# A change to a kernel

A Trainium2 kernel in Tile. Each change is traced through the code before it is run; then its result is given, and at the end why.

## The inputs

From the reference program:

~~~python
D_MODEL = 1024
BATCH = 1
SEQ = 512
DEPTH = 1
N_MIXERS = 4
QBLOCK = 128
NORM_EPS = 1e-6
NEG_BIG = -1e30
F32 = jnp.float32
DA_HEADS = 8
DA_HEAD_DIM = 64
DA_IN_WIDTH = 3 * DA_HEADS * 2 * DA_HEAD_DIM
NSA_HEADS = 16
NSA_KV_GROUPS = 2
NSA_HEAD_DIM = 64
NSA_QBLOCK = 64
CMP_BLOCK = 32
CMP_STRIDE = 16
CMP_HIDDEN = 256
SEL_BLOCK = 64
N_SELECT = 8
WINDOW = 512
NSA_IN_WIDTH = NSA_HEADS * NSA_HEAD_DIM + 6 * NSA_KV_GROUPS * NSA_HEAD_DIM + 3 * NSA_HEADS
GDN_HEADS = 8
GDN_HEAD_DIM = 128
GDN_CHUNK = 64
GDN_IN_WIDTH = 4 * GDN_HEADS * GDN_HEAD_DIM + 2 * GDN_HEADS
CONV_WIDTH = 4
LRU_WIDTH = D_MODEL
LRU_BLOCKS = 4
LRU_C = 8.0
N_GROUPS = 4
EXPERTS_PER_GROUP = 4
N_EXPERTS = N_GROUPS * EXPERTS_PER_GROUP
TOP_K_IN_GROUP = 2
D_EXPERT = 512
CTX_LEN = 256
GRID_W = 64
F_WIDTH = D_MODEL // 2
F_GROUPS = 4
F_GROUP_DIM = F_WIDTH // F_GROUPS
HEAD_DIM = 64
NA_WIDTH = D_MODEL - F_WIDTH
NA_HEADS = NA_WIDTH // HEAD_DIM
MIX_WIDTH = F_WIDTH + NA_WIDTH
WIN_ROWS_MAX = 8
def setup_inputs(seed=0):
    out = dict(first_inputs(seed))
    for name, value in second_inputs(seed + 1).items():
        if name != "x":
            out[name + "_2"] = value
    return out
def setup_inputs(seed=0):
    import zlib
    import numpy as np
    out = dict(_drawn_inputs(seed))
    spreads = {}
    factors = {'norm_ffn': 2.993,
     'da_q_norm': 4.668,
     'da_k_norm': 3.983,
     'da_lambda_q1': 2.874,
     'da_lambda_k2': 7.724,
     'da_subln': 3.412,
     'moe_b_group': 4.564,
     'moe_b_router': 8.0,
     'ctx_2': 2.855,
     'norm_g_2': 7.559,
     'b_ada_2': 3.702,
     'q_norm_g_2': 8.0,
     'k_norm_g_2': 8.0,
     'rel_bias_2': 40.174}
    for name, (base, spread) in spreads.items():
        noise = np.random.default_rng([zlib.crc32(name.encode()), seed]).standard_normal(out[name].shape)
        drawn = base * np.exp(spread * noise) if base else spread * noise
        out[name] = jnp.asarray(drawn.astype(out[name].dtype))
    for name, factor in factors.items():
        out[name] = (out[name] * factor).astype(out[name].dtype)
    return out
~~~

## The kernel

This version passes the check below. Parts that the changes do not touch are left out, as marked.

~~~python
import math
from contextlib import ExitStack
import numpy as np
import concourse.bass as bass
import concourse.tile as tile
from concourse import mybir
from concourse._compat import with_exitstack
F16 = mybir.dt.float16
F32 = mybir.dt.float32
I32 = mybir.dt.int32
AF = mybir.ActivationFunctionType
ALU = mybir.AluOpType
AX = mybir.AxisListType
PSUM = bass.MemoryType.PSUM
DRAM = bass.MemoryType.DRAM
P = 128
T = 512
D = 1024
NT = 4
KD = 8
EPS = 1e-6
NEG = -1e30
SW = 256.0
NE = 16
CAP = 96
NHALF = 257
def _table(items):
    t, n = {}, 0
    for name, w in items:
        t[name] = (n, n + w)
        n += w
    return t, n
COLS, NSMALL = _table((("qg", 1), ("kg", 1), ("subln", 1), ("q2g", 1), ("k2g", 1), ("g2", 8), ("cx", 8), ("cc", 8),
                       ("bada", 24), ("lam", 256), ("rb", 20), ("wr", 160), ("gffn", 8)))
CC, NCST = _table((("ident", 128), ("tri", 128), ("iota", CAP), ("tokid", 4), ("g16", NE), ("e96", NE), ("sel", 2),
                   ("hs", 8)))
MASTER0 = 256.0
def _consts():
    c = np.zeros((P, NCST), np.float32)
    def put(name, a):
        c[:, CC[name][0]:CC[name][1]] = np.broadcast_to(np.asarray(a, np.float32), (P, CC[name][1] - CC[name][0]))
    p = np.arange(P)[:, None]
    m = np.arange(512)[None, :] - 384 - p
    master = np.where(m > 0, NEG, MASTER0 * m).astype(np.float32)
    masks = np.zeros((P, 3, 256), np.float32)
    cc = np.arange(P) // 8
    kcw = np.arange(256) // 8
    for v, t in enumerate((0, 1, 3)):
        qc = 16 * t + cc[:, None]
        kc = 16 * t - 8 + kcw[None, :]
        cs = np.clip(qc - 8, 0, 48)
        ok = (kc >= cs) & (kc < cs + 16) & (kc >= 0) & (kc < 64)
        masks[:, v] = np.where(ok, 0.0, NEG)
    put("ident", np.eye(P))
    put("tri", p < np.arange(P)[None, :])
    put("iota", np.arange(CAP) - 4096)
    put("tokid", p + 128 * np.arange(4)[None, :])
    put("g16", np.arange(NE))
    put("e96", np.arange(NE) * CAP)
    put("sel", p % 32 == np.arange(2)[None, :])
    put("hs", 2.0 ** -np.arange(1, 9) / MASTER0)
    i = np.arange(256)
    half = (i % 4) * 64 + i // 4
    ls = np.append(half, 256)
    ang = 2 * np.pi * ((half[:, None] * ls[None, :]) % T) / T
    cs = np.concatenate([np.cos(ang), -np.sin(ang[:, :256])], 1)
    cs = cs.reshape(2, P, 513).transpose(1, 0, 2).reshape(P, 1026)
    nyq = np.cos(np.pi * ls)[None, :]
    d = np.arange(P)
    ang = 2 * np.pi * ((d[:, None] * d[None, :]) % P) / P
    cs128 = np.concatenate([np.cos(ang), np.sin(ang)], 1)
    f = np.float32
    return {"cst": c, "master": master, "mask": masks.reshape(P, 768), "dft": cs.astype(f), "nyq": nyq.astype(f),
            "dfg": cs128.astype(f)}
def _window(rel):
    q = np.arange(P)
    k = np.arange(256)
    dr = k[None, :] % 8 - q[:, None] % 8 + 7
    dc = np.clip(k[None, :] // 8 - 8 - q[:, None] // 8, -15, 15) + 15
    return rel[:, dr, dc].transpose(1, 0, 2).reshape(P, 8 * 256)
@with_exitstack
def block_kernel(ctx: ExitStack, tc: tile.TileContext, a, out, dbg=None):
    nc = tc.nc
    const = ctx.enter_context(tc.tile_pool(name="const", bufs=1))
    big = ctx.enter_context(tc.tile_pool(name="big", bufs=1))
    wk = ctx.enter_context(tc.tile_pool(name="wk", bufs=1))
    tiny = ctx.enter_context(tc.tile_pool(name="tiny", bufs=3))
    psm = ctx.enter_context(tc.tile_pool(name="psm", bufs=4, space=PSUM))
    pst = ctx.enter_context(tc.tile_pool(name="pst", bufs=2, space=PSUM))
    pss = ctx.enter_context(tc.tile_pool(name="pss", bufs=2, space=PSUM))
    dram = ctx.enter_context(tc.tile_pool(name="dram", bufs=1, space=DRAM))
    def bank(kind, name):
        return {"mm": psm, "tp": pst, "sc": pss}[kind].tile([P, 512], F32, tag=kind, name=name)
    def slot(name):
        return big.tile([P, 4096], F32, tag="slot", bufs=6, name=name)
    def xslot(name):
        return big.tile([P, 4096], F32, tag="x", name=name)
    def w4(name, dt=F32):
        t = wk.tile([P, D], F32, tag="w4", bufs=5, name=name)
        return t if dt == F32 else t.bitcast(dt)
    def w2(name):
        return wk.tile([P, 512], F32, tag="w2", bufs=5, name=name)
    def sqt(name):
        return wk.tile([P, 512], F32, tag="sq", bufs=2, name=name)
    def h15(name):
        return wk.tile([P, 768], F16, tag="h15", bufs=5, name=name)
    def mm(o, lhsT, rhs, start, stop):
        nc.tensor.matmul(o, lhsT=lhsT, rhs=rhs, start=start, stop=stop)
    def mm3(o, lh, ll, rh, rl, first, last):
        mm(o, lh, rh, first, False)
        mm(o, lh, rl, False, False)
        mm(o, ll, rh, False, last)
    def stt(o, in0, sc, in1, op0=ALU.mult, op1=ALU.add):
        return nc.vector.scalar_tensor_tensor(o, in0, sc, in1, op0=op0, op1=op1)
    def hilo(h, l, src, scale=1.0):
        nc.scalar.activation(h, src, AF.Copy, scale=scale)
        if isinstance(scale, float) and scale == 1.0:
            return nc.vector.tensor_tensor(l, src, h, op=ALU.subtract)
        return stt(l, src, scale, h, op1=ALU.subtract)
    x_in = xslot("x_in").rearrange("p (t d) -> p t d", t=NT)
    cst = const.tile([P, NCST], F32, name="cst")
    gmixB = w4("gmixB")
    sm = const.tile([P, NSMALL], F32, name="sm")
    nc.sync.dma_start(x_in[:, 0, :], a["x"][0:P, :])
    nc.sync.dma_start(gmixB, a["norm_mix"].partition_broadcast(P))
    nc.sync.dma_start(cst, a["cst"])
    for t in range(1, NT):
        nc.sync.dma_start(x_in[:, t, :], a["x"][t * P:(t + 1) * P, :])
    def S(name, i=0, n=1):
        lo = COLS[name][0]
        return sm[:, lo + i:lo + i + n]
    def K(name, i=0, n=None):
        lo, hi = CC[name]
        return cst[:, lo + i:(hi if n is None else lo + i + n)]
    ident = K("ident")
    mhalf = const.tile([P, 8], F32, name="mhalf")
    nc.gpsimd.memset(mhalf, -0.5)
    def load(src, name, width=4096, parts=1, q=None):
        t = slot(name)
        v = t[:, :width].rearrange("p (k n) -> p k n", k=src.shape[1])
        n = src.shape[1] // parts
        for i in range(parts):
            (q or nc.sync).dma_start(v[:, i * n:(i + 1) * n], src[:, i * n:(i + 1) * n])
        return t
    def cols(w, c):
        return w[:, c * 512:(c + 1) * 512].rearrange("(k p) n -> p k n", p=P)
    def rsqrt(ss, n, mult, eps, name):
        u = tiny.tile([P, n], F32, tag=f"rs{n}", name=name + "u")
        nc.vector.tensor_scalar(u, ss, mult, eps, op0=ALU.mult, op1=ALU.add)
        r = tiny.tile([P, n], F32, tag=f"rr{n}", name=name + "r")
        nc.gpsimd.tensor_tensor(r, u, mhalf[:, :n], op=ALU.pow)
        return r
    def row_rstd(src, name):
        ss = tiny.tile([P, 1], F32, tag="ss", name=name + "ss")
        junk = sqt(name + "j").bitcast(F16)
        nc.scalar.activation(junk, src, AF.Square, accum_out=ss)
        return rsqrt(ss, 1, 1.0 / D, EPS, name)
    def transpose_to(o, in_, n=P):
        nc.tensor.transpose(o, in_, ident[:n, :n])
    def flip_rows(src, h, l, t, nm, scale):
        for g in range(2):
            pt = bank("tp", f"{nm}{t}{g}")
            for k in range(4):
                transpose_to(pt[:, k * P:(k + 1) * P], src[:, (g * 4 + k) * P:(g * 4 + k + 1) * P])
            o = (slice(None), slice(g * 4, g * 4 + 4), slice(t * P, (t + 1) * P))
            hilo(h[o], l[o], pt.rearrange("p (k t) -> p k t", k=4), scale)
    class Fill:
        def __init__(self, gen, total):
            self.gen, self.total, self.done, self.live = gen, total, 0, True
        def step(self, n=1):
            for _ in range(n):
                if self.live:
                    try:
                        next(self.gen)
                        self.done += 1
                    except StopIteration:
                        self.live = False
        def upto(self, frac):
            while self.live and self.done < frac * self.total:
                self.step()
        def drain(self):
            while self.live:
                self.step()
    def run_all(*gens):
        for g in gens:
            for _ in g:
                pass
    class Weights:
        def __init__(self, src, name, scale=SW, parts=1, pieces=4, width=4096, dst=None, q=None):
            self.r = load(src, name, width, parts, q)
            self.s = dst
            self.name, self.scale, self.pieces, self.width, self.i = name, scale, pieces, width, 0
        def piece(self, n=1):
            for _ in range(n):
                if self.i == self.pieces:
                    return
                if self.s is None:
                    self.s = big.tile([P, 2, 4096], F16, tag="spl", bufs=2, name=self.name + "s")
                w = self.width // self.pieces
                c = slice(self.i * w, (self.i + 1) * w)
                hilo(self.s[:, 0, c], self.s[:, 1, c], self.r[:, c], self.scale)
                self.i += 1
        @property
        def w(self):
            self.piece(self.pieces)
            v = self.s.rearrange("p v (k n) -> p v k n", n=512)
            return v[:, 0], v[:, 1]
    DQ = 1.0 / (64.0 * SW)
    def heads_norm(ps, o, name, desc):
        sq = sqt(name + "sq")
        nc.scalar.activation(sq, ps, AF.Square)
        ss = tiny.tile([P, 8], F32, tag="ss8", name=name + "ss8")
        nc.vector.reduce_sum(ss, sq.rearrange("p (h d) -> p h d", d=64), axis=AX.X)
        r = rsqrt(ss, 8, 1.0 / 64, EPS / (desc * desc), name)
        nc.vector.tensor_tensor(o.rearrange("p (h d) -> p h d", d=64), ps.rearrange("p (h d) -> p h d", d=64),
                                r[:, :, None].to_broadcast([P, 8, 64]), op=ALU.mult)
    def pairs_T(nats, gain, th, tl, name):
        n = len(nats) * P
        for j in range(4):
            pt = bank("tp", f"{name}p{j}")
            for t, nat in enumerate(nats):
                transpose_to(pt[:, t * P:(t + 1) * P], nat[:, j * P:(j + 1) * P])
            hilo(th[:, j, :n], tl[:, j, :n], pt[:, :n], gain(j))
            yield
    def project(ah, al, t, w, name, kk=range(KD), every=KD):
        ps = bank("mm", name)
        s = slice(t * P, (t + 1) * P)
        for i, k in enumerate(kk):
            mm3(ps, ah[:, k, s], al[:, k, s], w[0][:, k, :], w[1][:, k, :], k == kk[0], k == kk[-1])
            if i % every == every - 1 and k != kk[-1]:
                yield
        return ps
    def proj_heads(ah, al, n, w, gain, th, tl, desc, nm, nxt, every, late):
        nats = []
        for t in range(n):
            if t % 2 == 0:
                pair = w4(f"{nm}nat{t}")
            nat = pair[:, (t % 2) * 512:(t % 2) * 512 + 512]
            ps = yield from project(ah, al, t, w.w, f"{nm}{t}", every=every)
            if t == 0 and late:
                yield from late.pop()
            heads_norm(ps, nat, f"{nm}{t}", desc)
            if nxt:
                nxt.piece(-(-4 // n))
            nats.append(nat)
            yield
        late.append(pairs_T(nats, gain, th, tl, nm))
    def proj_plain(ah, al, n, w, evac, nm, nxt, every, late):
        for t in range(n):
            ps = yield from project(ah, al, t, w.w, f"{nm}{t}", every=every)
            if t == 0 and late:
                yield from late.pop()
            evac(t, ps)
            if nxt:
                nxt.piece(-(-4 // n))
            yield
    hT = slot("hT").bitcast(F16).rearrange("p (v k t) -> p v k t", v=2, k=KD)
    hTh, hTl = hT[:, 0], hT[:, 1]
    W = {}
    W["q0"] = Weights(cols(a["da_w_in"], 0), "wq0", parts=4)
    nc.sync.dma_start(sm, a["small"])
    W["k0"] = Weights(cols(a["da_w_in"], 2), "wk0")
    for t in range(NT):
        r = row_rstd(x_in[:, t, :], f"n{t}")
        stt(x_in[:, t, :], x_in[:, t, :], r, gmixB, op1=ALU.mult)
        if t > 0:
            flip_rows(x_in[:, t - 1, :], hTh, hTl, t - 1, "hp", 64.0)
        if t == 2:
            W["q0"].piece(2)
    flip_rows(x_in[:, NT - 1, :], hTh, hTl, NT - 1, "hp", 64.0)
    W["q0"].piece(2)
    lp = const.tile([P, 2], F32, name="lp")
    lj = const.tile([P, 64], F32, name="lj")
    for i in range(2):
        nc.vector.tensor_tensor_reduce(out=lj, in0=S("lam", 128 * i, 64), in1=S("lam", 128 * i + 64, 64), scale=1.0,
                                       scalar=0.0, op0=ALU.mult, op1=ALU.add, accum_out=lp[:, i:i + 1])
    le = const.tile([P, 2], F32, name="le")
    nc.scalar.activation(le, lp, AF.Exp)
    lam = const.tile([P, 1], F32, name="lam")
    lt = const.tile([P, 1], F32, name="lt")
    nc.vector.tensor_sub(lt, le[:, 0:1], le[:, 1:2])
    nc.vector.tensor_scalar(lam, lt, 0.2, -1.0, op0=ALU.add, op1=ALU.mult)
    gq = const.tile([P, 8], F32, name="gq")
    gk = const.tile([P, 8], F32, name="gk")
    for h in range(8):
        up = -((2 - h) // 2)
        nc.vector.tensor_scalar_mul(gq[:, h:h + 1], S("qg"), 16.0 * 2.0 ** up)
        nc.vector.tensor_scalar_mul(gk[:, h:h + 1], S("kg"), 16.0 * 2.0 ** (h - 2 - up))
    g2 = const.tile([P, 2], F32, name="g2s")
    nc.vector.tensor_scalar_mul(g2, S("q2g", 0, 2), 16.0)
    wog = const.tile([P, 1], F32, name="wog")
    nc.vector.tensor_scalar_mul(wog, S("subln"), 0.8 * SW)
    tri = const.tile([P, P], F16, name="tri")
    nc.vector.tensor_copy(tri, K("tri"))
    ones = const.tile([P, P], F16, name="ones")
    nc.gpsimd.memset(ones, 1.0)
    tokid = const.tile([P, 4], F16, name="tokid")
    nc.vector.tensor_copy(tokid, K("tokid"))
    misc = const.tile([P, 1152], F32, tag="misc", name="misc_a")
    master = misc[:, :512]
    nc.gpsimd.dma_start(master, a["master"])
    wrg = const.tile([P, KD, 20], F32, name="wrg")
    nc.vector.tensor_tensor(wrg, S("wr", 0, 160).rearrange("p (k n) -> p k n", k=KD),
                            S("gffn", 0, 8)[:, :, None].to_broadcast([P, KD, 20]), op=ALU.mult)
    vx = xslot("v01").bitcast(F16).rearrange("p (f v t n) -> p f v t n", f=2, v=2, t=NT)
    QK = [None, None]
    def proj_qkv(hf, every, nxt):
        late = []
        qk = QK[hf]
        vh, vl = vx[:, hf, 0], vx[:, hf, 1]
        W[f"v{hf}"] = Weights(cols(a["da_w_in"], 4 + hf), f"wv{hf}")
        yield from proj_heads(hTh, hTl, NT, W[f"q{hf}"], lambda j: gq[:, hf * 4 + j:hf * 4 + j + 1], qk[:, 0], qk[:, 1], DQ,
                              f"q{hf}", W[f"k{hf}"], every, late)
        if hf == 0:
            W["q1"] = Weights(cols(a["da_w_in"], 1), "wq1")
        yield from proj_heads(hTh, hTl, NT, W[f"k{hf}"], lambda j: gk[:, hf * 4 + j:hf * 4 + j + 1], qk[:, 2], qk[:, 3], DQ,
                              f"k{hf}", W[f"v{hf}"], every, late)
        if hf == 0:
            W["k1"] = Weights(cols(a["da_w_in"], 3), "wk1")
        def evac(t, ps):
            hilo(vh[:, t, :], vl[:, t, :], ps, 1.0 / SW)
        yield from proj_plain(hTh, hTl, NT, W[f"v{hf}"], evac, f"v{hf}", nxt, every, late)
    def qkslot(hf):
        QK[hf] = slot(f"qk{hf}").bitcast(F16).rearrange("p (v j t) -> p v j t", v=4, j=4)
    def attention(hf, fill):
        qh, ql, kh, kl = (QK[hf][:, i] for i in range(4))
        vh, vl = vx[:, hf, 0], vx[:, hf, 1]
        steps = [(h, i) for h in range(4) for i in range(NT)]
        st = {}
        pos = {}
        sums_h = {}
        def scores(h, i):
            n = P * (i + 1)
            nm = f"{hf * 4 + h}{i}"
            pscs = [bank("sc", f"s{nm}{c}") for c in range(2)]
            for step in range(3):
                for c in range(2):
                    r = slice(c * 64, c * 64 + 64)
                    A = (qh, qh, ql)[step]
                    B = (kh, kl, kh)[step]
                    mm(pscs[c][:, :n], A[r, h, i * P:(i + 1) * P], B[r, h, :n], step == 0, step == 2)
            st[h, i] = pscs
        def soft1(h, i):
# ... lines 344 to 347 left out
            if i == 0:
                sums_h[h] = tiny.tile([P, 2, 4], F32, tag="sums", name="sums" + nm)
            sums = sums_h[h]
            pex = []
            for c, ps in enumerate(st[h, i]):
                z = w2(f"z{nm}{c}")
                mx = tiny.tile([P, 1], F32, tag="mx", name=f"mx{nm}{c}")
                nc.vector.tensor_tensor_reduce(out=z[:, :n], in0=ps[:, :n], in1=master[:, 384 - P * i:],
                                               scale=1.0, scalar=-3e38, op0=ALU.add, op1=ALU.max, accum_out=mx)
                nmx = tiny.tile([P, 1], F32, tag="nmx", name=f"nmx{nm}{c}")
# ... lines 358 to 361 left out
        def soft2(h, i):
            n = P * (i + 1)
            nm = f"{hf * 4 + h}{i}"
            pex, sums = st[h, i], sums_h[h]
            rho = tiny.tile([P, 1], F32, tag="rho", name="rho" + nm)
            nc.vector.reciprocal(rho, sums[:, 1, i:i + 1])
            nc.vector.tensor_scalar(rho, rho, sums[:, 0, i:i + 1], lam, op0=ALU.mult, op1=ALU.mult)
            stt(pex[0][:, :n], pex[1][:, :n], rho, pex[0][:, :n])
            st[h, i] = pex[0]
        def flip(h, i):
            n = P * (i + 1)
            nm = f"{hf * 4 + h}{i}"
            pd = st[h, i]
            pt = bank("tp", "pt" + nm)
            for b in range(i + 1):
                transpose_to(pt[:, b * P:(b + 1) * P], pd[:, b * P:(b + 1) * P])
            pth, ptl = h15("pth" + nm), h15("ptl" + nm)
            hilo(pth[:, :n], ptl[:, :n], pt[:, :n], 256.0)
            st[h, i] = (pth, ptl)
        def values(h, i):
            if i == 0:
                pos[h] = bank("mm", f"o{hf * 4 + h}")
            pth, ptl = st.pop((h, i))
            hs = slice(h * P, (h + 1) * P)
            for b in range(i + 1):
                bs = slice(b * P, (b + 1) * P)
                mm3(pos[h][:, i * P:(i + 1) * P], pth[:, bs], ptl[:, bs], vh[:, b, hs], vl[:, b, hs], b == 0, b == i)
        def norm_o(h):
# ... lines 390 to 393 left out
            ss = tiny.tile([P, 4], F32, tag="oss", name=f"oss{head}")
            nc.vector.reduce_sum(ss, sq.rearrange("p (h d) -> p h d", d=P), axis=AX.X)
            ep = tiny.tile([P, 4], F32, tag="oep", name=f"oep{head}")
# ... lines 397 to 401 left out
        def scale_o(h):
            head = hf * 4 + h
            po, r = pos[h]
            on = w2(f"on{head}")
            nc.vector.tensor_tensor(on.rearrange("p (h d) -> p h d", d=P), po.rearrange("p (h d) -> p h d", d=P),
                                    r[:, :, None].to_broadcast([P, 4, P]), op=ALU.mult)
            pos[h] = on
        def flip_o(h):
            head = hf * 4 + h
            on = pos.pop(h)
            pt = bank("tp", f"ot{head}")
            for i in range(NT):
                transpose_to(pt[:, i * P:(i + 1) * P], on[:, i * P:(i + 1) * P])
            hilo(oTh[:, head, :].rearrange("p (c r) -> p c r", r=8), oTl[:, head, :].rearrange("p (c r) -> p c r", r=8),
                 pt.rearrange("p (r c) -> p c r", r=8))
# ... lines 417 to 439 left out
    qkslot(1)
    oT = slot("oT").bitcast(F16).rearrange("p (v k t) -> p v k t", v=2, k=KD)
    oTh, oTl = oT[:, 0], oT[:, 1]
    W["q1"].piece(4)
    attention(0, Fill(proj_qkv(1, 2, None), 56))
    csil = const.tile([P, KD, 32], F32, name="csil")
# ... lines 446 to 448 left out
    mod = const.tile([P, 24, 2], F32, name="mod")
    aff = const.tile([P, 2, KD], F32, name="aff")
    def modulation(n):
        r = load(cols(a["w_ada"], n), f"ada{n}").rearrange("p (k n) -> p k n", k=KD)
        yield
        ps = bank("mm", f"adap{n}")
# ... lines 455 to 469 left out
    XP = slot("XP").rearrange("p (t d) -> p t d", t=NT)
    cnT = const.tile([P, 4096], F16, tag="late", name="cnT")
    cnh, cnl = (cnT[:, i * 2048:(i + 1) * 2048].rearrange("p (k t) -> p k t", k=KD) for i in range(2))
    def out_rows(t, c, half):
        ps = bank("sc" if half and c else "mm", f"y{half}{t}{c}")
        s = slice(t * P, (t + 1) * P)
        cs = slice(c * 512, (c + 1) * 512)
        wh, wl = (v.rearrange("p (k c) n -> p k c n", c=2) for v in ws[half].w)
        for k in range(4):
            mm3(ps, oTh[:, half * 4 + k, s], oTl[:, half * 4 + k, s], wh[:, k, c, :], wl[:, k, c, :], k == 0, k == 3)
            if half == 0 and k == 1:
                yield
        stt(XP[:, t, cs], ps, 1.0 / (64.0 * SW), XP[:, t, cs])
        yield
# ... lines 484 to 502 left out
    def spread(col, o, nm):
        for c in range(2):
            ps = bank("mm", f"{nm}{c}")
            for q in range(4):
                mm(ps[:, q * P:(q + 1) * P], col(c * 4 + q).to_broadcast([P, P]), ident, True, True)
            nc.scalar.activation(o[:, c * 512:(c + 1) * 512], ps, AF.Copy)
            yield
    def wout(i):
        return Weights(a["da_w_out"][i * 512:(i + 1) * 512].rearrange("(k p) n -> p k n", p=P), f"wo{i}", wog)
    EW = []
    def eload():
        n = len(EW)
        if n < 3 * NE:
            e, j = divmod(n, 3)
            nm = ("w_gate", "w_up", "w_down")[j]
            EW.append(Weights(a[nm][e].rearrange("(k p) n -> p k n", p=P), f"{nm}{e}", dst=sdown if j == 2 else None))
    def behind():
        ada = {n: modulation(n) for n in range(6)}
# ... lines 521 to 543 left out
    attention(1, Fill(behind(), 44))
    sdown = xslot("sdown").bitcast(F16).rearrange("p (v n) -> p v n", v=2)
    gainB = w4("gainB")
    nc.gpsimd.dma_start(gainB, a["norm_ffn"].partition_broadcast(P))
    xs_d = dram.tile([T, D], F32, name="xs_d")
    y_d = dram.tile([NE * CAP, D], F32, name="y_d")
# ... lines 550 to 552 left out
    def row_norm(t):
        rs[t] = row_rstd(XP[:, t, :], f"m{t}")
    def scaled_rows(t):
        xs = w4(f"xs{t}")
        stt(xs, XP[:, t, :], rs[t], gainB, op1=ALU.mult)
        nc.gpsimd.dma_start(xs_d[t * P:(t + 1) * P, :], xs)
    def flip_x(t, g):
        if g == 0:
            xTs[t] = w4(f"xT{t}").rearrange("p (k t) -> p k t", k=KD)
        pt = bank("tp", f"xTp{t}{g}")
        for k in range(4):
            transpose_to(pt[:, k * P:(k + 1) * P], XP[:, t, (g * 4 + k) * P:(g * 4 + k + 1) * P])
        o, i = xTs[t][:, g * 4:g * 4 + 4, :], pt.rearrange("p (k t) -> p k t", k=4)
        if g == 0:
            nc.scalar.activation(o, i, AF.Copy)
        else:
            nc.vector.tensor_copy(o, i)
    def logits(t):
        for k in range(KD):
            mm(lgp[:, t * 20:(t + 1) * 20], xTs[t][:, k, :], wrg[:, k, :], k == 0, k == KD - 1)
# ... lines 573 to 594 left out
    mk = const.tile([P, 1152], F32, tag="misc", name="misc_m")
    off = [0]
    def t3(shape, dt=F32):
        n = int(np.prod(shape))
        v = mk[:, off[0]:off[0] + n]
        off[0] += n
        if dt != F32:
            v = v.bitcast(dt)[:, :n]
        if len(shape) > 1:
            names = "abcd"[:len(shape)]
            v = v.rearrange(f"p ({' '.join(names)}) -> p {' '.join(names)}", **{c: s for c, s in zip(names, shape)})
        return v
# ... lines 607 to 609 left out
    def biased(t):
        stt(lg[:, t, :], lgp[:, t * 20:(t + 1) * 20], rs[t], S("rb", 0, 20))
# ... lines 612 to 625 left out
    def first_max(v, n, oh):
        m = t3([4])
        nc.vector.reduce_max(m, v, axis=AX.X)
        nc.vector.tensor_tensor(oh, v, m[:, :, None].to_broadcast([P, 4, n]), op=ALU.is_ge)
        stt(oh, oh, -64.0, K("g16", 0, n)[:, None, :].to_broadcast([P, 4, n]))
        i = t3([4])
        nc.vector.tensor_reduce(i, oh, axis=AX.X, op=ALU.min)
        nc.vector.tensor_tensor(oh, oh, i[:, :, None].to_broadcast([P, 4, n]), op=ALU.is_equal)
        return m, oh
# ... lines 635 to 640 left out
    OH = t3([2, 4, NE])
# ... lines 642 to 644 left out
    m2, o2 = first_max(les2, NE, OH[:, 1])
    A16 = t3([4, NE], F16)
    nc.vector.tensor_tensor(A16, o1, o2, op=ALU.add)
    pk = bank("sc", "pk")
# ... lines 649 to 660 left out
    def slots_of(e):
        se = h15(f"se{e}")[:, :4 * CAP].rearrange("p (t c) -> p t c", t=4)
        nc.vector.tensor_tensor(se, rkm[:, :, e:e + 1].to_broadcast([P, 4, CAP]),
                                K("iota")[:, None, :].to_broadcast([P, 4, CAP]), op=ALU.is_equal)
        pi = bank("tp", f"pi{e}")
        for t in range(NT):
            mm(pi[:CAP, :1], se[:, t, :], tokid[:, t:t + 1], t == 0, t == NT - 1)
        return nc.vector.tensor_copy(ix[:CAP, e:e + 1], pi[:CAP, :1])
    DG = 1.0 / (64.0 * SW)
    HS = 16.0
    W4 = 4 * CAP
    xgs, ht, psg = {}, {}, {}
    def gather(e):
        xg = w4(f"xg{e}")
        nc.gpsimd.indirect_dma_start(out=xg[:CAP, :], out_offset=None, in_=xs_d[:, :],
                                     in_offset=bass.IndirectOffsetOnAxis(ap=ix[:CAP, e:e + 1], axis=0))
        xgs[e] = xg
    def flip_tokens(e):
        xg = xgs[e]
        h, l = h15(f"xgh{e}"), h15(f"xgl{e}")
        for g in range(2):
            pt = bank("tp", f"xgp{e}{g}")
            for k in range(4):
                transpose_to(pt[:, k * CAP:(k + 1) * CAP], xg[:CAP, (g * 4 + k) * P:(g * 4 + k + 1) * P], CAP)
            last = hilo(h[:, g * W4:(g + 1) * W4], l[:, g * W4:(g + 1) * W4], pt[:, :W4], 64.0)
        xgs[e] = [v.rearrange("p (k t) -> p k t", k=KD) for v in (h, l)]
        return last
# ... lines 688 to 701 left out
    def silu(e):
        sg = w2(f"sg{e}")
        nc.scalar.activation(sg[:, :W4], psg[e, 0][:, :W4], AF.Silu, scale=DG)
        ht[e] = sg
    def gated(e):
        sg = ht[e]
        stt(sg[:, :W4], psg[e, 1][:, :W4], DG * HS, sg[:, :W4], op1=ALU.mult)
        hx = h15(f"hx{e}")
        hilo(hx[:, :W4], hx[:, W4:], sg[:, :W4])
        ht[e] = hx
# ... lines 712 to 768 left out
    for e in range(NE):
# ... lines 770 to 778 left out
        else:
            W["k"] = Weights(cols(a["w_in"], 3), "bk")
            W["v"] = Weights(cols(a["w_in"], 4), "bv")
        nxt = EW[3 * e + 3] if e + 1 < NE else None
        if e > 0:
# ... lines 784 to 792 left out
    with tc.If(most > CAP):
# ... lines 794 to 798 left out
        y2_d = dram.tile([CAP, D], F32, name="y2_d")
        rr, rw, ri, xix = t3([4]), t3([4]), t3([4], I32), t3([1], I32)
        with tc.For_i(1, (T + CAP - 1) // CAP, 1):
            nc.vector.tensor_scalar(rj, rj, -float(CAP), None, op0=ALU.add)
            with tc.For_i(0, NE, 1) as e:
# ... lines 804 to 820 left out
                for j, nm in enumerate(("w_gate", "w_up")):
                    r = slot("x" + nm).rearrange("p (k n) -> p k n", k=KD)
                    nc.sync.dma_start(r, a[nm][bass.ds(e, 1)].rearrange("o (k p) n -> p (o k) n", p=P))
                    ps = bank("mm", f"xgu{j}")
# ... lines 825 to 830 left out
                nc.vector.tensor_tensor(sg[:, :W4], pgu[1][:, :W4], sg[:, :W4], op=ALU.mult)
                r = slot("xw_down").rearrange("p (k n) -> p k n", k=4)
                nc.sync.dma_start(r, a["w_down"][bass.ds(e, 1)].rearrange("o (k p) n -> p (o k) n", p=P))
                y = w4("xy")
# ... lines 835 to 850 left out
                for v in (rj, w16):
                    nc.vector.tensor_copy(tmp, v)
                    nc.vector.tensor_copy(v[:, :, :NE - 1], tmp[:, :, 1:])
                    nc.vector.tensor_copy(v[:, :, NE - 1:], tmp[:, :, :1])
    yg = [slot(f"yg{i}").rearrange("p (t d) -> p t d", t=NT) for i in range(2)]
    def fetch(t):
        for j in range(2):
            nc.gpsimd.indirect_dma_start(out=yg[j][:, t, :], out_offset=None, in_=y_d[:, :],
                                         in_offset=bass.IndirectOffsetOnAxis(ap=posi[:, j, t:t + 1], axis=0))
    def combined(t):
        for j in range(2):
            stt(XP[:, t, :], yg[j][:, t, :], wmain[:, j, t:t + 1], XP[:, t, :])
    if dbg == "x2":
# ... lines 864 to 869 left out
        return
    kvc = slot("kvc")
    kvc16 = kvc[:, :2048].bitcast(F16)
    kch, kcl = (kvc16[:, i * 1024:(i + 1) * 1024].rearrange("p (j t) -> p j t", j=4) for i in range(2))
    vch, vcl = (kvc16[:, 2048 + i * 1024:2048 + (i + 1) * 1024].rearrange("p (t n) -> p t n", t=2) for i in range(2))
    AB = [w4(f"AB{i}") for i in range(2)]
    xnT = slot("xnT").bitcast(F16).rearrange("p (v k t) -> p v k t", v=2, k=KD)
    xh, xl = xnT[:, 0], xnT[:, 1]
    xr = {}
    rr = {}
    def row_scale(t):
        rr[t] = row_rstd(XP[:, t, :], f"xn{t}")
    def row_affine(t):
        x = w4(f"xr{t}")
        stt(x, XP[:, t, :], rr[t], AB[0], op1=ALU.mult)
        nc.gpsimd.tensor_tensor(x, x, AB[1], op=ALU.add)
        xr[t] = x
    def row_flip(t):
        flip_rows(xr[t], xh, xl, t, "xnp", 16.0)
    def evac_vc(t, ps):
        hilo(vch[:, t, :], vcl[:, t, :], ps, 1.0 / SW)
    late = []
    cps = {}
    def project_c(nm, t):
        ps = bank("mm", f"{nm}{t}")
        w = W[nm[0]].w
        s = slice(t * P, (t + 1) * P)
        for k in range(KD):
            mm3(ps, cnh[:, k, s], cnl[:, k, s], w[0][:, k, :], w[1][:, k, :], k == 0, k == KD - 1)
        cps[nm, t] = ps
    def load_bias(j):
        nb = lc[:, 1024:1536]
        nc.gpsimd.dma_start(nb, a["nbias"][:, j * 512:(j + 1) * 512])
        nc.gpsimd.tensor_scalar(nb, nb, 2048.0, None, op0=ALU.mult)
    late = []
    with tc.manual_schedule():
        gated(NE - 1)
        W["k"].piece(1)
        down(NE - 1, W["k"])
        W["k"].piece(1)
        for t in range(NT):
            fetch(t)
        W["v"].piece(2)
        run_all(spread(lambda k: aff[:, 0, k:k + 1], AB[0], "aB"))
        W["v"].piece(1)
        run_all(spread(lambda k: mod[:, k, 0:1], AB[1], "bB"))
        W["v"].piece(1)
        project_c("kc", 0)
        project_c("kc", 1)
        project_c("vc", 0)
        combined(0)
        row_scale(0)
        combined(1)
        row_affine(0)
        row_scale(1)
        combined(2)
        row_affine(1)
        row_flip(0)
        row_scale(2)
        evac_vc(0, cps["vc", 0])
        project_c("vc", 1)
        combined(3)
        row_scale(3)
        W["q"] = Weights(cols(a["w_in"], 2), "bq", q=nc.scalar)
        row_affine(2)
        row_flip(1)
        evac_vc(1, cps["vc", 1])
        row_affine(3)
        cnat = w4("kcnat")
        heads_norm(cps["kc", 0], cnat[:, :512], "kc0", D2)
        row_flip(2)
        heads_norm(cps["kc", 1], cnat[:, 512:], "kc1", D2)
        row_flip(3)
        maskb = const.tile([P, 1152], F32, tag="misc", name="misc_b")
        mask = maskb[:, :768]
        nc.sync.dma_start(mask, a["mask"])
        lc = const.tile([P, 2048], F32, tag="late", name="late_b")
        nbm = [lc[:, i * 512:(i + 1) * 512] for i in range(2)]
        for t in nbm:
            nc.gpsimd.memset(t[:, 256:], 0.0)
        load_bias(0)
    late.append(pairs_T([cnat[:, :512], cnat[:, 512:]], lambda j: g2[:, 1:2], kch, kcl, "kc"))
    qkx = slot("qkx").bitcast(F16).rearrange("p (v j t) -> p v j t", v=4, j=4)
    qxh, qxl, kxh, kxl = (qkx[:, i] for i in range(4))
    run_all(proj_heads(xh, xl, NT, W["k"], lambda j: g2[:, 1:2], kxh, kxl, D2, "kx", None, KD, late))
    W["ng"] = Weights(cols(a["w_in"], 5), "ngw")
    ngv = slot("ngv")
    ng = ngv[:, :2048].rearrange("p (t n) -> p t n", t=NT)
    vx16 = ngv[:, 2048:].bitcast(F16).rearrange("p (v t n) -> p v t n", v=2, t=NT)
    vxh, vxl = vx16[:, 0], vx16[:, 1]
    VT = [[(0, 448, 64), (64, 0, 64)]] + [[(0, 64 + 128 * i, 128)] for i in range(3)]
    for b in range(4):
        ps = bank("mm", f"vx{b}")
        vw = W["v"].w
        for k in range(KD):
            for o, s0, n in VT[b]:
                s = slice(s0, s0 + n)
                mm3(ps[o:o + n, :], xh[:, k, s], xl[:, k, s], vw[0][:, k, :], vw[1][:, k, :], k == 0, k == KD - 1)
        if b == 0:
            run_all(late.pop())
        hilo(vxh[:, b, :], vxl[:, b, :], ps, 1.0 / SW)
        W["q"].piece()
    W["f"] = Weights(cols(a["w_in"], 0), "bf")
    run_all(proj_heads(xh, xl, NT, W["q"], lambda j: g2[:, 0:1], qxh, qxl, D2, "qx", W["ng"], KD, late))
    for t in range(NT):
        s = slice(t * P, (t + 1) * P)
        ps = bank("mm", f"ng{t}")
        gw = W["ng"].w
        for k in range(KD):
            mm3(ps, xh[:, k, s], xl[:, k, s], gw[0][:, k, :], gw[1][:, k, :], k == 0, k == KD - 1)
        if t == 0:
            run_all(late.pop())
        W["f"].piece()
        nc.scalar.activation(ng[:, t, :], ps, AF.Silu, scale=D2)
    cT = xslot("cT").bitcast(F16).rearrange("p (v k t) -> p v k t", v=2, k=KD)
    cTh, cTl = cT[:, 0], cT[:, 1]
    dfg = lc[:, 1536:1792].bitcast(F16).rearrange("p (v n) -> p v n", v=2)
    yT = kvc[:, 2048:].bitcast(F16).rearrange("p (v g t) -> p v g t", v=2, g=4)
    SC = 1.0 / 65536.0
    def fourier():
        dft = w2("dft")[:, :256]
        nc.gpsimd.dma_start(dft, a["dfg"])
        hilo(dfg[:, 0], dfg[:, 1], dft, 1024.0)
        abh, abl = (w4(f"ab{i}", F16).rearrange("p (s g c) -> p s g c", s=2, g=4) for i in range(2))
        cr = load(a["dft"].rearrange("p (s n) -> p s n", s=2), "dftr", 1026)
        fw = W["f"].w
        fold, nyps = {}, {}
        nyh, nyl = lc[0:1, 1792:].bitcast(F16), maskb[0:1, 768:1024].bitcast(F16)
        def first(g):
            fh, fl = fold[g]
            ps = bank("mm", f"ab{g}")
            for s in range(2):
                for q in range(2):
                    cs = slice(q * 256 + s * P, q * 256 + (s + 1) * P)
                    ds_ = slice(q * P, (q + 1) * P)
                    mm3(ps[:, s * 256 + q * P:s * 256 + (q + 1) * P], fh[:, cs], fl[:, cs], dfg[:, 0, ds_], dfg[:, 1, ds_],
                        True, True)
            nyp = bank("tp", f"nyp{g}")
            mm3(nyp[0:1, :P], fh[:, 512:513], fl[:, 512:513], dfg[:, 0, :P], dfg[:, 1, :P], True, True)
            yield
            hilo(abh[:, :, g, :], abl[:, :, g, :], ps.rearrange("p (s c) -> p s c", s=2), 1.0 / 4096.0)
            hilo(nyh[:, g * P:(g + 1) * P], nyl[:, g * P:(g + 1) * P], nyp[0:1, :P], 1.0 / 4096.0)
            yield
        for g in range(4):
            ps = bank("mm", f"u{g}")
            gs = slice(g * P, (g + 1) * P)
            for k in range(KD):
                mm3(ps, fw[0][:, k, gs], fw[1][:, k, gs], xh[:, k, :], xl[:, k, :], k == 0, k == KD - 1)
                if k % 2:
                    yield
            ut = w4(f"u{g}")
            u = ut[:, :512]
            nc.scalar.activation(u, ps, AF.Copy, scale=1.0 / SW)
            if g > 0:
                yield from first(g - 1)
            uv = u.rearrange("p (c r) -> p c r", r=8)
            f = w4(f"f{g}")
            for s, op in enumerate((ALU.add, ALU.subtract)):
                fv = f[:, s * 256:(s + 1) * 256].rearrange("p (c r) -> p c r", r=4)
                nc.vector.tensor_tensor(fv[:, 1:], uv[:, 1:, 0:4], uv[:, 63:0:-1, 7:3:-1], op=op)
                nc.vector.tensor_tensor(fv[:, 0, 1:4], uv[:, 0, 1:4], uv[:, 0, 7:4:-1], op=op)
            nc.vector.tensor_copy(f[:, 0:1], u[:, 0:1])
            nc.vector.memset(f[:, 256:257], 0.0)
            nc.vector.tensor_copy(f[:, 512:513], u[:, 4:5])
            fold[g] = h15(f"fh{g}")[:, :513], h15(f"fl{g}")[:, :513]
            hilo(*fold[g], f[:, :513])
            yield
        W["fg"] = Weights(cols(a["w_in"], 1), "fgw")
        yield from first(3)
        cw = big.tile([P, 2, 4096], F16, tag="spl", bufs=2, name="dfts")
        hilo(cw[:, 0, :1026], cw[:, 1, :1026], cr[:, :1026], 1024.0)
        cwh, cwl = (cw[:, i, :1026].rearrange("p (s n) -> p s n", s=2) for i in range(2))
        nyq = w2("nyq")[0:1, :257]
        nc.gpsimd.dma_start(nyq, a["nyq"])
        nys = const.tile([1, 257], F16, name="nys")
        nc.vector.tensor_scalar(nys, nyq, 1024.0, None, op0=ALU.mult)
        for g in range(4):
            pp_, pq = bank("mm", f"yp{g}"), bank("mm", f"yq{g}")
            for s in range(2):
                mm3(pp_[:, :257], abh[:, s, g, :P], abl[:, s, g, :P], cwh[:, s, :257], cwl[:, s, :257], s == 0, False)
                mm3(pq[:, :256], abh[:, s, g, P:], abl[:, s, g, P:], cwh[:, s, 257:], cwl[:, s, 257:], s == 0, s == 1)
            gs = slice(g * P, (g + 1) * P)
            mm(pp_[:, :257], nyh[:, gs], nys, False, False)
            mm(pp_[:, :257], nyl[:, gs], nys, False, True)
            yield
            t = w4(f"yt{g}")
            q, yv = t[:, :256], t[:, 512:]
            nc.scalar.activation(q, pq[:, :256], AF.Copy, scale=SC)
            qv = q.rearrange("p (c r) -> p c r", r=4)
            pv = pp_[:, :256].rearrange("p (c r) -> p c r", r=4)
            y8 = yv.rearrange("p (c r) -> p c r", r=8)
            stt(y8[:, :, 0:4], pv, SC, qv)
            stt(y8[:, 63:0:-1, 7:3:-1], pv[:, 1:], SC, qv[:, 1:], op1=ALU.subtract)
            stt(y8[:, 0, 7:4:-1], pv[:, 0, 1:4], SC, qv[:, 0, 1:4], op1=ALU.subtract)
            nc.vector.tensor_scalar(yv[:, 4:5], pp_[:, 256:257], SC, None, op0=ALU.mult)
            hilo(yT[:, 0, g, :], yT[:, 1, g, :], yv)
            W["fg"].piece()
            yield
        f4 = Weights(a["w_four"].rearrange("(k p) n -> p k n", p=P), "wfour", width=2048)
        W["o0"] = Weights(cols(a["w_out"], 0), "bo0")
        fos = {}
        def fouriered(t):
            s = slice(t * P, (t + 1) * P)
            ps = bank("mm", f"fo{t}")
            for g in range(4):
                mm3(ps, yT[:, 0, g, s], yT[:, 1, g, s], f4.w[0][:, g, :], f4.w[1][:, g, :], g == 0, g == 3)
            yield
            fg = fos[t]
            stt(fg[:, 512:], ps, D2, fg[:, :512], op1=ALU.mult)
            yield
            pt = bank("tp", f"fT{t}")
            for k in range(4):
                transpose_to(pt[:, k * P:(k + 1) * P], fg[:, 512 + k * P:512 + (k + 1) * P])
            hilo(cTh[:, 0:4, s], cTl[:, 0:4, s], pt.rearrange("p (k t) -> p k t", k=4), 4.0)
        for t in range(NT):
            ps = yield from project(xh, xl, t, W["fg"].w, f"fg{t}", every=2)
            fos[t] = w4(f"fg{t}")
            nc.scalar.activation(fos[t][:, :512], ps, AF.Silu, scale=D2)
            f4.piece()
            yield
            if t > 0:
                yield from fouriered(t - 1)
        W["o0"].piece(2)
        yield from fouriered(3)
        W["o0"].piece(2)
    ISC = 1.0 / 2048.0
    KEYS = [[(0, 448, 64), (64, 0, 192)], [(0, 64, 256)], [(0, 192, 256)], [(0, 320, 192), (192, 0, 64)]]
    VB = [[0, 1], [1, 2], [2, 3], [3, 0]]
    def neighbours(fill):
        steps = [(j, t) for j in range(4) for t in range(NT)]
        st, pos = {}, {}
        def scores(j, t):
            pscs = [bank("sc", f"ns{t}{j}{c}") for c in range(2)]
            for (o, s0, n), (bh, bl) in [(x, (kxh, kxl)) for x in KEYS[t]] + [((256, 0, 256), (kch, kcl))]:
                for step in range(3):
                    for c in range(2):
                        r = slice(c * 64, c * 64 + 64)
                        A = (qxh, qxh, qxl)[step]
                        B = (bh, bl, bh)[step]
                        mm(pscs[c][:, o:o + n], A[r, j, t * P:(t + 1) * P], B[r, j, s0:s0 + n], step == 0, step == 2)
            st[j, t] = pscs
        def soft(j, t):
            if t == 0:
                if j > 0:
                    load_bias(j)
                pos[j, "b"] = lc[:, 1024:1536]
                pos[j, "s"] = tiny.tile([P, 8], F32, tag="nsum", name=f"nsum{j}")
            sums = pos[j, "s"]
            zs = []
            for c in range(2):
                nm = f"n{j}{t}{c}"
                m = nbm[c]
                if t != 2:
                    v = (0, 1, 1, 2)[t] * 256
                    nc.gpsimd.tensor_tensor(m[:, :256], pos[j, "b"][:, c * 256:(c + 1) * 256], mask[:, v:v + 256], op=ALU.add)
                z = w2("z" + nm)
                mx = tiny.tile([P, 1], F32, tag="mx", name="mx" + nm)
                nc.vector.tensor_tensor_reduce(out=z, in0=st[j, t][c], in1=m, scale=1.0, scalar=-3e38, op0=ALU.add,
                                               op1=ALU.max, accum_out=mx)
                nmx = tiny.tile([P, 1], F32, tag="nmx", name="nmx" + nm)
                nc.vector.tensor_scalar(nmx, mx, -ISC, None, op0=ALU.mult)
                nc.scalar.activation(z, z, AF.Exp, bias=nmx, scale=ISC, accum_out=sums[:, 2 * t + c:2 * t + c + 1])
                zs.append(z)
            st[j, t] = zs
        def flip(j, t):
            ps = []
            for c in range(2):
                z = st[j, t][c]
                nm = f"n{j}{t}{c}"
                pt = bank("tp", "pt" + nm)
                for b in range(4):
                    transpose_to(pt[:, b * P:(b + 1) * P], z[:, b * P:(b + 1) * P])
                pth, ptl = h15("pth" + nm), h15("ptl" + nm)
                hilo(pth[:, :512], ptl[:, :512], pt, 256.0)
                ps.append((pth, ptl))
            st[j, t] = ps
        def values(j, t):
            if t == 0:
                pos[j] = bank("mm", f"na{j}")
            for c in range(2):
                pth, ptl = st[j, t][c]
                hs = slice((2 * j + c) * 64, (2 * j + c + 1) * 64)
                os_ = slice((2 * t + c) * 64, (2 * t + c + 1) * 64)
                for b in range(4):
                    bs = slice(b * P, (b + 1) * P)
                    vh, vl, vb = (vxh, vxl, VB[t][b]) if b < 2 else (vch, vcl, b - 2)
                    mm3(pos[j][:, os_], pth[:, bs], ptl[:, bs], vh[:, vb, hs], vl[:, vb, hs], b == 0, b == 3)
        def gated_o(j):
            rc = tiny.tile([P, 8], F32, tag="nrc", name=f"nrc{j}")
            nc.vector.reciprocal(rc, pos[j, "s"])
            nc.vector.tensor_scalar(rc, rc, 1.0 / 4096.0, None, op0=ALU.mult)
            on = sqt(f"non{j}")
            nc.vector.tensor_tensor(on.rearrange("p (h d) -> p h d", d=64), pos[j].rearrange("p (h d) -> p h d", d=64),
                                    rc[:, :, None].to_broadcast([P, 8, 64]), op=ALU.mult)
            nc.vector.tensor_tensor(on.rearrange("p (t d) -> p t d", t=4), on.rearrange("p (t d) -> p t d", t=4),
                                    ng[:, :, j * P:(j + 1) * P], op=ALU.mult)
            pos[j] = on
        def flip_o(j):
            pt = bank("tp", f"nT{j}")
            for t in range(NT):
                transpose_to(pt[:, t * P:(t + 1) * P], pos[j][:, t * P:(t + 1) * P])
            hilo(cTh[:, 4 + j, :], cTl[:, 4 + j, :], pt, 4.0)
        n = len(steps)
        for s in range(n + 4):
            if s < n:
                scores(*steps[s])
            fill.upto((s + 0.4) / (n + 1))
            if s < n:
                soft(*steps[s])
            if 1 <= s <= n:
                flip(*steps[s - 1])
            if s >= 2 and (s - 2) % 4 == 3 and s - 2 < n:
                gated_o(steps[s - 2][0])
            fill.upto((s + 0.8) / (n + 1))
            if 1 <= s <= n:
                values(*steps[s - 1])
            if s >= 3 and (s - 3) % 4 == 3 and s - 3 < n:
                flip_o(steps[s - 3][0])
        fill.drain()
    neighbours(Fill(fourier(), 72))
    gB = w4("gB")
    gxc = const.tile([P, KD], F32, name="gxc")
    nc.vector.tensor_scalar(gxc, mod[:, 16:24, 0], 1.0 / (4.0 * SW), None, op0=ALU.mult)
    run_all(spread(lambda k: gxc[:, k:k + 1], gB, "gB"))
    W["o1"] = Weights(cols(a["w_out"], 1), "bo1")
    ow = [W["o0"].w, W["o1"].w]
    op = out.rearrange("(r c) d -> c r d", r=8)
    for t in range(NT):
        for c in range(2):
            ps = bank("mm", f"z{t}{c}")
            for k in range(KD):
                s = slice(t * P, (t + 1) * P)
                mm3(ps, cTh[:, k, s], cTl[:, k, s], ow[c][0][:, k, :], ow[c][1][:, k, :], k == 0, k == KD - 1)
            cs = slice(c * 512, (c + 1) * 512)
            o = w2(f"out{t}{c}")
            nc.vector.tensor_tensor(o, ps, gB[:, cs], op=ALU.mult)
            nc.vector.tensor_tensor(XP[:, t, cs], XP[:, t, cs], o, op=ALU.add)
        nc.sync.dma_start(op[16 * t:16 * t + 16], XP[:, t, :])
def host_arrays(i):
    f = lambda n: np.asarray(i[n])
    rep = lambda v: np.broadcast_to(np.asarray(v).reshape(1, -1), (P, np.size(v)))
    colT = lambda v: np.asarray(v).reshape(-1, P).T
    parts = {
        "qg": np.tile(f("da_q_norm")[0], 2)[:, None],
        "kg": np.tile(f("da_k_norm")[0], 2)[:, None],
        "subln": f("da_subln")[0][:, None],
        "q2g": np.tile(f("q_norm_g_2")[0], 2)[:, None],
        "k2g": np.tile(f("k_norm_g_2")[0], 2)[:, None],
        "g2": colT(f("norm_g_2")[0]),
        "cx": colT(f("c_2")[0]),
        "cc": colT(f("c_ctx_2")),
        "bada": colT(f("b_ada_2")[0]),
# ... lines 1222 to 1226 left out
    return {
        "x": f("x")[0], "small": np.concatenate([parts[n] for n in COLS], 1), **_consts(),
        "da_w_in": f("da_w_in")[0], "da_w_out": f("da_w_out")[0], "norm_mix": f("norm_mix")[0], "norm_ffn": f("norm_ffn")[0],
        "w_gate": f("moe_w_gate")[0], "w_up": f("moe_w_up")[0], "w_down": f("moe_w_down")[0],
        "w_ada": f("w_ada_2")[0], "w_in": f("w_in_2")[0], "w_four": f("w_four_2")[0], "w_out": f("w_out_2")[0],
        "ctx": f("ctx_2")[0], "nbias": _window(f("rel_bias_2")[0]),
    }
def kernel(**inputs):
# ... lines 1235 to 1239 left out
    for n, v in arrays.items():
        aps[n[3:]] = nc.dram_tensor(n, v.shape, mybir.dt.from_np(v.dtype), kind="ExternalInput").ap()
    out = nc.dram_tensor("out", (T, D), F32, kind="ExternalOutput").ap()
# ... lines 1243 to 1247 left out
~~~

## The check

Each version is built for the chip and then run in the instruction-level simulator with its race detector on. The run must end, and the outputs must be finite and agree with the reference within bounds. A version can fail by a data race, a semaphore race, a deadlock, NaN or inf, wrong values, a read of memory that it has not written, or a refusal by the build. The simulator fills memory that was never written with NaN and refuses most reads of bytes that still belong to an earlier tile. Tile gives a tile its slot at its first write; tiles of one tag take their slots in the order in which the code first writes them, while other ready work may be reordered; a deadlock over slots is found when the kernel is built.

## Change 1, to the kernel above

~~~diff
--- before.py
+++ after.py
@@ -92,9 +92,9 @@
     def bank(kind, name):
         return {"mm": psm, "tp": pst, "sc": pss}[kind].tile([P, 512], F32, tag=kind, name=name)
     def slot(name):
-        return big.tile([P, 4096], F32, tag="slot", bufs=6, name=name)
+        return big.tile([P, 4096], F32, tag="slot", bufs=9, name=name)
     def xslot(name):
-        return big.tile([P, 4096], F32, tag="x", name=name)
+        return slot(name)
     def w4(name, dt=F32):
         t = wk.tile([P, D], F32, tag="w4", bufs=5, name=name)
         return t if dt == F32 else t.bitcast(dt)
@@ -195,7 +195,7 @@
                 if self.i == self.pieces:
                     return
                 if self.s is None:
-                    self.s = big.tile([P, 2, 4096], F16, tag="spl", bufs=2, name=self.name + "s")
+                    self.s = slot(self.name + "s").bitcast(F16).rearrange("p (v n) -> p v n", v=2)
                 w = self.width // self.pieces
                 c = slice(self.i * w, (self.i + 1) * w)
                 hilo(self.s[:, 0, c], self.s[:, 1, c], self.r[:, c], self.scale)
@@ -1036,7 +1036,7 @@
             yield
         W["fg"] = Weights(cols(a["w_in"], 1), "fgw")
         yield from first(3)
-        cw = big.tile([P, 2, 4096], F16, tag="spl", bufs=2, name="dfts")
+        cw = slot("dfts").bitcast(F16).rearrange("p (v n) -> p v n", v=2)
         hilo(cw[:, 0, :1026], cw[:, 1, :1026], cr[:, :1026], 1024.0)
         cwh, cwl = (cw[:, i, :1026].rearrange("p (s n) -> p s n", s=2) for i in range(2))
         nyq = w2("nyq")[0:1, :257]
@@ -1066,7 +1066,6 @@
             W["fg"].piece()
             yield
         f4 = Weights(a["w_four"].rearrange("(k p) n -> p k n", p=P), "wfour", width=2048)
-        W["o0"] = Weights(cols(a["w_out"], 0), "bo0")
         fos = {}
         def fouriered(t):
             s = slice(t * P, (t + 1) * P)
@@ -1086,6 +1085,8 @@
             fos[t] = w4(f"fg{t}")
             nc.scalar.activation(fos[t][:, :512], ps, AF.Silu, scale=D2)
             f4.piece()
+            if t == NT - 1:
+                W["o0"] = Weights(cols(a["w_out"], 0), "bo0")
             yield
             if t > 0:
                 yield from fouriered(t - 1)
~~~

### Trace

1. Hunks.
- `slot`: `bufs` 6 to 9. `xslot` returns `slot`, so x_in, v01, sdown and cT leave tag "x".
- `Weights.piece`: the split tile leaves tag "spl" (2 bufs) and becomes a bitcast `slot`.
- `cw` ("dfts"): the same move.
- The `W["o0"]` load after `f4` is removed.
- The `W["o0"]` load is added at `t == NT - 1`, after `f4.piece()`.
No PSUM tile or explicit semaphore is touched.

2. Space. Before: 6+1+2 tiles of 16384 B per partition = 147456 B. After: 9 × 16384 = 147456 B. All printed uses of "x" and "spl" are gone.

3. Shapes. [P,4096] F32 bitcasts to [P,8192] F16, and `"p (v n) -> p v n", v=2` gives [P,2,4096], the old shape. `"p v (k n) -> p v k n", n=512` gives k=8. `f4` (width 2048) writes columns 0..2047 and reads g=0..3, exactly those. `cw` writes and reads `:1026`. The writers remain `hilo` on ScalarE and VectorE into SBUF.

4. Main question: one tag now fixes one first-write order. Does any first write need a tenth slot that only a later tile of the tag could free? Live tiles are counted in code order.

5. Opening. x_in, wq0, wk0, hT, wq0s = 5; x_in and wq0 then end. `proj_qkv(0)` adds wv0, wk0s, wq1, qk0, wv0s, wk1 and v01 as predecessors end, and leaves hT, qk0, v01, wq1, wk1. During `attention(0)`, taking oT as already live (worst case): hT, qk0, v01, oT, wq1s, wk1, wv1, wk1s = 8. Then wq1s and wk1 end, qk1 and wv1s enter: 8 again.

6. `behind`, the expert loop and most of the `tc.If` body are left out, so the `eload`, `wout` and `ada` order cannot be counted.

7. Manual section. XP, bk, bv, sdown, bks = 5. `down` ends sdown; bk ends once its pieces are done, at the latest at `.w` in `project_c("kc", 0)`. Even with bk held, yg0, yg1 and bvs give XP, bk, bv, bks, yg0, yg1, bvs = 7. After bk and bv end: 5. xnT (`row_flip(0)`) and kvc (`evac_vc(0)`) make 7. `combined(3)` ends both yg before "bq": XP, bks, bvs, xnT, kvc, bq = 6.

8. The kx projection ends bks: 5. First writes follow as ngw (6), qkx (`late.pop()` at b=0; 7), ngv (8), bqs (9). Exactly full, none waiting. In the old split this point held 7 tiles of a 6-slot tag; that count is resolved by reordering, since bq's pieces could run first into "spl". That reordering is now forbidden, but it is not needed, because the slot sdown vacated covers it.
After b=3, bvs and bq end: 7. bf 8, ngws 9. The qx projection ends bqs and ngw: 7; bfs 8. The ng loop ends ngws and bf, leaving XP, xnT, kvc, qkx, ngv (five long-lived) plus bfs.

9. `fourier` inside `neighbours`, taking cT as already live (worst case; `flip_o(0)` writes it at s=6). Five + cT + bfs + dftr = 8. bfs ends with the u3 matmuls, before "fgw": 7. fgw 8, dfts 9. Its `hilo` ends dftr: 8. fgws at g=0: 9. After g=3, dfts and fgw end: five + cT + fgws = 7. wfour 8; wfours at t=0: 9. The old position of bo0 would have made this 10, which the move avoids.

10. New position of bo0. At t=1, `fouriered(0)` calls `f4.w`, which emits the remaining pieces, so wfour ends there. At t=3 the projection has ended fgws and xnT (flip/values of `neighbours` never read xh). Live: XP, kvc, qkx, ngv, cT, wfours = 6; bo0 7; bo0s 8. `W["o0"]` is set before its first use, `W["o0"].piece(2)` after the loop; `fill.drain()` finishes the generator before `ow` reads it. Each piece reads `self.r` columns that the DMA writes whole, and Tile orders that read after the load. bo1 and bo1s enter with only XP, cT and bo0s live.

11. Stale data? Merging changes addresses. Each tile is released after all its accessors, and no printed read touches columns that the tile itself did not write (step 3).

12. Weighing. Space is equal, the views are legal, and no printed peak exceeds 9. The riskiest new access is the first write of wfours with all nine slots taken, closed by `W["o0"] = Weights(...)` now standing under `if t == NT - 1`. The remaining possible fault is a slot deadlock at build in the uncounted stretch of step 6; no printed line shows one. The forecast is a pass.

Verdict before the run: it passes the check (chance of passing: 66 in 100).

### Result

The version passed the check.

## Why change 1 passed

A near version deadlocked:

~~~text
DeadlockException: Deadlock detected!
Tile wfours_10049 (needed by I-10050, InstActivation from kernel.py::116) is waiting for a slot of tag 'slot' of pool 'big' (bufs=9); all of that tag's slots are held by XP_1893, bo0_9982, cT_9005, fgws_9788, kvc_8041, ngv_8545, qkx_8384, wfour_9980, xnT_8044.
Tile zn301_10406 (needed by I-10408, InstCustomDveAnt from kernel.py::1127) is waiting for a slot of tag 'w2' of pool 'wk' (bufs=5); all of that tag's slots are held by zn220_10175, zn221_10181, zn230_10284, zn231_10291, zn300_10399.
[cut]
~~~

From that version to this one:

~~~diff
--- before.py
+++ after.py
@@ -1067,5 +1067,4 @@
             yield
         f4 = Weights(a["w_four"].rearrange("(k p) n -> p k n", p=P), "wfour", width=2048)
-        W["o0"] = Weights(cols(a["w_out"], 0), "bo0")
         fos = {}
         def fouriered(t):
@@ -1087,4 +1086,6 @@
             nc.scalar.activation(fos[t][:, :512], ps, AF.Silu, scale=D2)
             f4.piece()
+            if t == NT - 1:
+                W["o0"] = Weights(cols(a["w_out"], 0), "bo0")
             yield
             if t > 0:
~~~

The deciding place is the end of `fourier`, though the trace counts nine live tiles earlier too. All 16384-byte tiles now share the tag 'slot' with `bufs=9`. The deciding rule is the check's: a tile gets its slot at its first write, and tiles of one tag are first written in code order. The message only shows its effect.

At the first `f4.piece()`, eight tiles hold slots: XP, xnT, kvc, qkx, ngv, cT, fgws and wfour. wfours is the ninth and fits.

The near version keeps `W["o0"] = Weights(cols(a["w_out"], 0), "bo0")` right after `f4`, so bo0's load takes the ninth slot first. The message shows that: wfours_10049 waits, and the holders are those eight plus bo0_9982. wfour is freed only by the pieces that write wfours, and bo0 only by bo0s, which must follow wfours. The others still have readers later in code order. For fgws and xnT one is the fg2 projection, whose 'mm' bank must be first written after that of fo0, and fo0 reads wfours.

Under `if t == NT - 1`, bo0 comes after wfours, and after `fouriered(0)` has called `f4.w` and so issued every read of wfour. bo0 then has a slot that no later tile must free.

In the original kernel the early load was safe because wfours went to "spl" and cT to "x". The 'w2' wait in the message is likely a consequence.

On a chip. No chip run of this version is shown, and a pass in the simulator leaves that open.

The trace in hindsight. Step 9 decided it: its ten tiles with bo0 in the old position are the message's nine holders, name for name, plus the waiting wfours. Step 10 closed the new position. Step 8's "7 tiles of a 6-slot tag" is right as a count in code order: XP, xnT, kvc, bq, ngw, qkx and ngv. In the old split, bq's pieces could go into "spl" and free bq before ngv was written; in the merged tag bqs must follow ngv, and nine slots hold all of them. Step 5's qk0 and step 7's `down` rested on left-out lines. The pass settles step 6's doubt about a slot deadlock in the uncounted stretch.

To carry over. When several pool tags are merged into one, count the live tiles at every first write in code order, and check each early prefetch: it must not take the slot that a tile written after it needs in order to free its own source.
